# A change to a kernel

A Trainium2 kernel in raw Bass. Each change is traced through the code before it is run; then its result is given, and at the end why.

## The inputs

From the reference program:

~~~python
D_MODEL = 1024
BATCH = 1
SEQ = 256
DEPTH = 2
CTX_LEN = 256
GRID_W = 64
EPS = 1e-6
SSM_WIDTH = 512
SSM_GROUP = 16
SSM_GROUPS = SSM_WIDTH // SSM_GROUP
SSM_STATE = 64
DT_MIN = 0.001
DT_MAX = 0.1
RET_WIDTH = 512
RET_HEADS = 4
RET_HEAD_DIM = RET_WIDTH // RET_HEADS
RET_CHUNK = 128
ROPE_BASE = 10000.0
PEER_HEADS = 8
PEER_NKEYS = 128
PEER_EXPERTS = PEER_NKEYS * PEER_NKEYS
PEER_DKEY = 128
PEER_TOPK = 16
PEER_BLOCK = 128
IN_COLS = SSM_WIDTH + 4 * RET_WIDTH + 2 * D_MODEL
IN_SPLITS = (SSM_WIDTH, SSM_WIDTH + RET_WIDTH, SSM_WIDTH + 2 * RET_WIDTH,
             SSM_WIDTH + 3 * RET_WIDTH, SSM_WIDTH + 4 * RET_WIDTH,
             SSM_WIDTH + 4 * RET_WIDTH + D_MODEL)
kernel_name = "hybrid_s5_retention_peer_diffusion_trunk"
~~~

The reference program's inputs, by name, type and shape:

~~~text
x: float32 [1, 256, 1024]
c: float32 [1, 1024]
ctx: float32 [1, 256, 1024]
c_ctx: float32 [1024]
w_mod: float32 [2, 1024, 6144]
b_mod: float32 [2, 6144]
norm1_g: float32 [2, 1024]
norm2_g: float32 [2, 1024]
w_in: float32 [2, 1024, 4608]
ssm_B_re: float32 [2, 32, 64, 16]
ssm_B_im: float32 [2, 32, 64, 16]
ssm_C_re: float32 [2, 32, 16, 64]
ssm_C_im: float32 [2, 32, 16, 64]
ssm_D: float32 [2, 512]
ssm_lam_re_f: float32 [2, 32, 64]
ssm_lam_im_f: float32 [2, 32, 64]
ssm_log_dt_f: float32 [2, 32]
ssm_lam_re_b: float32 [2, 32, 64]
ssm_lam_im_b: float32 [2, 32, 64]
ssm_log_dt_b: float32 [2, 32]
w_ssm_glu: float32 [2, 512, 2048]
ret_decay_f: float32 [2, 4]
ret_decay_b: float32 [2, 4]
w_ret_up: float32 [2, 512, 1024]
w_out: float32 [2, 1024, 1024]
peer_w_q: float32 [2, 1024, 1024]
peer_sub_keys: float32 [2, 8, 2, 128, 64]
peer_u: float32 [2, 16384, 1024]
peer_v: float32 [2, 16384, 1024]
final_norm_g: float32 [1024]
~~~

## The kernel

This version passes the check below. Parts that the changes do not touch are left out, as marked.

~~~python
import math
from contextlib import ExitStack
import concourse.bass as bass
import numpy as np
from concourse import mybir
P = 128
DM = 1024
KD = DM // P
CTX, SEQ = 256, 256
TL = CTX + SEQ
DEPTH = 2
SSM = 512
# ... lines 13 to 17 left out
NH, NK, TOPK = 8, 128, 16
CANDS = TOPK + (TOPK - 1) * TOPK // 2
HALF = 64
RING = 4
SLOT = 2048
MOD_UNITS = 24
# ... lines 24 to 26 left out
MERGE_UNITS, OUT_UNITS, WQ_UNITS = 8, 4, 4
# ... lines 28 to 37 left out
N_BMOD, N_G, N_FG, N_LAM, N_DEC, N_D, N_C = 0, 96, 128, 136, 328, 344, 352
N_N = 368
# ... lines 40 to 45 left out
S_DT, S_TH, S_T0, S_T1, S_T2, S_COS, S_SIN, S_K = range(8, 16)
STAGES = [("mod", 0, 0)]
for _l in range(DEPTH):
    STAGES += [("norm1", _l, 0), ("front", _l, 0), ("s5", _l, 0), ("ret", _l, 0), ("merge", _l, 0)]
    for _h in ((1, 0) if _l < DEPTH - 1 else (1,)):
# ... lines 51 to 60 stand in the diff
        out[st] = base
        base += units_of(st)
    return out
BASE = first_units()
X_COUNT, _n = {}, 0
for _st in STAGES:
    X_COUNT[_st] = _n
    _n += OUT_UNITS if _st[0] == "merge" else _st[0] == "experts"
# ... lines 69 to 74 stand in the diff
    def __init__(self, eng, sem):
        self.eng, self.sem, self.n, self.extra = eng, sem, 0, None
    def value(self):
        return self.n if self.extra is None else self.extra + self.n
    def link(self, ins):
        self.mark(ins)
        self.eng.wait_ge(self.sem, self.value())
    def mark(self, ins):
        ins.then_inc(self.sem, 1)
# ... lines 84 to 89 left out
def build_program(nc, a, until=None):
    stages = STAGES if until is None else STAGES[:until]
    ctx = ExitStack()
    with ctx:
        def sb(name, shape, dt=F32, on=ctx):
            return on.enter_context(nc.sbuf_tensor(name, shape, dt))
        def sem(name):
            return ctx.enter_context(nc.semaphore(name))
        lend = ExitStack()
        xT = sb("xT", [P, KD, TL], on=lend)
# ... lines 100 to 103 left out
        ehi = sb("ehi", [P, 4, DM], F32R)
        cst = sb("cst", [P, C_N])
        par = sb("par", [P, N_N])
        s5p = sb("s5p", [P, 8, DEPTH * 2 * NT + 1])
        lg = sb("lg", [P, DEPTH * 2 * RH])
        modT = sb("modT", [P, DEPTH, 6, KD, 2])
# ... lines 110 to 117 left out
        hT = sb("hT", [P, KD, TL], on=mix)
# ... lines 119 to 122 left out
        qT, gT, gsT, grT = pj[:, 0:4, :], pj[:, 4:8, :], pj[:, 8:16, :], pj[:, 16:24, :]
        sub = ExitStack()
        mrow0 = sb("mrow0", [2, 6 * DM], on=sub)
        s5w = sb("s5w", [P, 8, DEPTH * 2 * NT], on=sub)
        s5k = sb("s5k", [P, DEPTH * 2 * NT], I32, on=sub)
# ... lines 128 to 133 stand in the diff
        phase = sb("phase", [P, 2, TL], on=sub)
        turns = sb("turns", [P, 2, TL], I32, on=sub)
        absp = sb("absp", [P, 2, TL], on=sub)
        tab = sb("tab", [P, 2, 2, TL], on=sub)
        bu = sb("bu", [P, 2, 2, TL], on=sub)
        rot = sb("rot", [P, 2, TL], on=sub)
        gst = sb("gst", [P, 2, 2, TL], on=sub)
        prod = sb("prod", [P, 2, 4, TL], on=sub)
        cpr = sb("cpr", [P, 2, 3, 4, 32], on=sub)
        ctmp = sb("ctmp", [P, 2, 4, 32], on=sub)
        sub.close()
        sub = ExitStack()
        decay = sb("decay", [P, RH, 2, 512], on=sub)
        dtmp = sb("dtmp", [P, RH, 512], on=sub)
        sd = sb("sd", [P, 2, 6, 256], on=sub)
        oT = sb("oT", [P, RH, TL], on=sub)
        osq = sb("osq", [P, RH, TL], on=sub)
        sub.close()
        sub = ExitStack()
        mT = sb("mT", [P, KD, TL], on=sub)
        sgb = sb("sgb", [P, 2, TL], on=sub)
        mt1 = sb("mt1", [P, 2, TL], on=sub)
        mt2 = sb("mt2", [P, 2, TL], on=sub)
        sub.close()
# ... lines 158 to 172 left out
        gate = sb("gate", [P, NK, 256], on=over)
# ... lines 174 to 178 left out
        mrow1 = sb("mrow1", [2, 6 * DM], on=over)
        qrT = sb("qrT", [P, NH, 256], on=over)
        keys = sb("keys", [P, NH, 256], on=over)
        sc = sb("sc", [P, 2, NH * 2, NK], on=over)
        sc2 = sb("sc2", [P, 4, NK], on=over)
# ... lines 184 to 198 left out
        yout = sb("yout", [P, 2, DM], on=over)
# ... lines 200 to 202 left out
        over.close()
        peer.close()
        ps = ctx.enter_context(nc.psum_tensor("ps", [P, 8, 512], F32))
        const_in = sem("const_in")
# ... lines 207 to 213 stand in the diff
        cond_ready, mod_row, mod_col, mod_done = sem("cond_ready"), sem("mod_row"), sem("mod_col"), sem("mod_done")
        s5_lam, s5_angle, s5_trig = sem("s5_lam"), sem("s5_angle"), sem("s5_trig")
        sq_ready, mean_ready, std_ready, h_ready = sem("sq_ready"), sem("mean_ready"), sem("std_ready"), sem("h_ready")
        h_scaled = sem("h_scaled")
        proj_out = sem("proj_out")
        bu_ready, bu_copied = sem("bu_ready"), sem("bu_copied")
        phase_ready, table_ready = sem("phase_ready"), sem("table_ready")
        g_ready, prod_ready, cprime_ready, readout = sem("g_ready"), sem("prod_ready"), sem("cprime_ready"), sem("readout")
        turned = sem("turned")
        turns_ready, y_out = sem("turns_ready"), sem("y_out")
        eq_ready, eq_times = sem("eq_ready"), sem("eq_times")
        hot_eq = sem("hot_eq")
        rope_ps, roped = sem("rope_ps"), sem("roped")
        decay_arg, decay_ready = sem("decay_arg"), sem("decay_ready")
        score_ps, sd_ready, o_ps, o_copied = sem("score_ps"), sem("sd_ready"), sem("o_ps"), sem("o_copied")
        osq_ready, omean_ready, ostd_ready, yr_ready, ys_ready = (
            sem("osq_ready"), sem("omean_ready"), sem("ostd_ready"), sem("yr_ready"), sem("ys_ready"))
        gates_on, sg_ready, m_ready, x_ready = sem("gates_on"), sem("sg_ready"), sem("m_ready"), sem("x_ready")
        qr_ready, score_out, score_ready = sem("qr_ready"), sem("score_out"), sem("score_ready")
        exp_in, exp_out, pick_ready, pick_ps, pick_col = (
            sem("exp_in"), sem("exp_out"), sem("pick_ready"), sem("pick_ps"), sem("pick_col"))
        hot_ready, gate_ps, gate_ready = sem("hot_ready"), sem("gate_ps"), sem("gate_ready")
        uhi_ready, ulo_ready, vhi_ready, vlo_ready = sem("uhi_ready"), sem("ulo_ready"), sem("vhi_ready"), sem("vlo_ready")
        a_ready, act_ready, w_ready, y_ready, y_col = (
            sem("a_ready"), sem("act_ready"), sem("w_ready"), sem("y_ready"), sem("y_col"))
        y_copied = sem("y_copied")
        fin_ready = sem("fin_ready")
# ... lines 241 to 247 left out
        def arrived(eng, u, i=None, per=0):
            n = 16 * (u // RING + 1)
            eng.wait_ge(unit_in[u % RING], n if i is None else i * (16 * per // RING) + n)
        def unit_used(eng, u, i=None, per=0):
            n = u // RING + 1
            eng.wait_ge(used[u % RING], n if i is None else i * (per // RING) + n)
        def slot(u, k, n):
            return ring[:, u % RING, 0:k * n].rearrange("p (k n) -> p k n", n=n)
        CREDIT = {s.name: n for s, n in ((readout, 2), (g_ready, 4), (phase_ready, 3), (table_ready, 2), (prod_ready, 2), (bu_copied, 1),
                                         (mod_row, 4), (gate_ready, 4), (gate_ps, 4), (w_ready, 2), (y_out, 1))}
        def count(eng, s, n):
            eng.wait_ge(s, n + CREDIT[s.name])
        def pool_turns(l):
            return layer_width(l)[0] > 0
        def layer_width(l):
            return (0, TL) if l < DEPTH - 1 else (CTX, TL)
        block = ctx.enter_context(nc.Block())
        @block.sync
        def _(sp):
            sp.dma_start(cst[:, :], a["consts"]).then_inc(const_in, 16)
            sp.dma_start(par[:, :], a["params"]).then_inc(const_in, 16)
            sp.dma_start(xT[:, :, :], a["x_t"]).then_inc(const_in, 16)
            def load(u, src, i=None, per=0):
                n = u // RING
                if i is None:
# ... lines 273 to 278 left out
            def stream(u, src, count):
                head = RING if u < RING else 0
                for k in range(head):
                    load(u + k, src[k])
                turns_ = (count - head) // RING
                with sp.Fori(0, turns_) as i:
                    for k in range(RING):
                        load(u + head + k, src[bass.ds(i * RING + (head + k), 1)].rearrange("o p n -> (o p) n"), i, RING)
            for st in stages:
                kind, l, h = st
                u = BASE[st]
                if kind == "mod":
                    stream(u, a["w_mod"][0], MOD_UNITS)
                elif kind == "front":
                    for k in range(FRONT_UNITS):
                        load(u + k, a["w_front"][l, k])
                    sp.wait_ge(h_ready, KD * (norms_before(("norm1", l, 0)) + 1))
                    sp.dma_start(mcst[:, :], a["mixer_consts"]).then_inc(mcst_in, 16)
                elif kind == "s5":
# ... lines 298 to 300 left out
                    with sp.Fori(1, S5_ITER) as i:
                        for k in (0, None, 1, 2):
                            if k is None:
# ... lines 304 to 308 left out
                elif kind == "merge":
                    stream(u, a["w_merge"][l], MERGE_UNITS)
                    stream(u + MERGE_UNITS, a["w_out"][l], OUT_UNITS)
                elif kind == "route":
# ... lines 313 to 320 stand in the diff
                    sp.wait_ge(fin_ready, KD)
                    sp.dma_start(a["out"], fout[:, :, :]).then_inc(stored, 16)
                    sp.wait_ge(stored, 16)
        @block.gpsimd
        def _(pool):
            for st in stages:
                kind, l, h = st
                if kind == "s5":
                    lo = layer_width(l)[0]
                    w = TL - lo
                    def turned_part(n, i):
                        count(pool, table_ready, i * 8 + (l * 33 + n + 1))
                        count(pool, bu_copied, i * 4 + (l * 16 + n // 2 + 1))
# ... lines 334 to 338 left out
                    def products(n, i):
                        d = n % 2
                        count(pool, readout, i * 8 + (l * 32 + n - 1))
# ... lines 342 to 353 left out
                    def turn(i, ahead):
                        for n in range(8):
                            count(pool, g_ready, i * 8 + (l * 32 + n + 1))
# ... lines 357 to 366 left out
                elif kind == "route":
                    p = passes_before(st)
                    pool.wait_ge(h_ready, KD * (norms_before(("norm2", l, h)) + 1))
                    pool.dma_start(a["x_scratch"], xT[:, :, :]).then_inc(x_held, 16)
                    for tb in range(2):
                        pool.wait_ge(eq_ready, 2 * p + tb + 1)
                        e4 = eq[:, tb, 0, :, :].rearrange("p (h k) a -> p h k a", h=NH)
                        t4 = topf[:, tb, 0::2, :].unsqueeze(2).to_broadcast([P, NH, TOPK, TOPK])
                        pool.tensor_tensor(e4, e4, t4, ALU.mult).then_inc(eq_times, 1)
                elif kind == "gates":
                    p = passes_before(st)
                    with pool.Fori(0, 16) as i:
                        for g in range(4):
                            pool.wait_ge(hot_eq, i * 4 + (64 * p + g + 1))
                            pool.wait_ge(x_held, 16 * (p + 1))
                            g_ = idxT[:, 2, bass.ds(i * 16 + 4 * g, 4)].unsqueeze(2).to_broadcast([P, 4, P])
                            o = hot[:, g, 1, :, :]
# ... lines 384 to 391 stand in the diff
            def mm(out, w, x, start, stop, **k):
                return pe.matmul(out, w, x, start=start, stop=stop, **k)
            def norm_mean(st, sqb, w):
                n = norms_before(st)
                for k in range(KD):
                    pe.wait_ge(sq_ready, KD * n + k + 1)
                    last = mm(ps[:, 7, 0:w], cst[:, C_ONES_D:C_ONES_D + P], sqb[:, k, :], k == 0, k == KD - 1)
                last.then_inc(mean_ready, 1)
# ... lines 400 to 406 stand in the diff
                        for c in range(KD):
# ... lines 408 to 426 stand in the diff
                elif kind == "final":
                    norm_mean(st, sq2, 256)
                elif kind == "front":
                    for k in range(FRONT_UNITS):
# ... lines 431 to 435 left out
                        if k in (2, 3):
                            for t in range(TL // P):
                                for j in range(2):
                                    for c in range(KD):
                                        last = mm(ps[:, b + t // 2, (t % 2) * 256 + j * P:(t % 2) * 256 + j * P + P],
                                                  hT[:, c, t * P:(t + 1) * P], w[:, j * KD + c, :], c == 0, c == KD - 1)
                        else:
                            for j in range(2):
                                for c in range(KD):
                                    if k + j == 0:
                                        pe.wait_ge(h_ready, KD * norms_before(("norm1", l, 0)) + c + 1)
                                    last = mm(ps[:, b + j, :], w[:, j * KD + c, :], hT[:, c, :], c == 0, c == KD - 1)
                        last.then_inc(used[(u + k) % RING], 1)
                elif kind == "s5":
# ... lines 450 to 453 left out
                    def drive(q, i):
                        count(pe, bu_copied, i * 4 + (l * 16 + q))
# ... lines 456 to 459 left out
                    def side(k, i):
# ... lines 461 to 465 left out
                        for j in range(2):
                            for c in range(KD):
                                last = mm(ps[:, b + j, 0:w_], w[:, j * KD + c, :], hT[:, c, lo:hi],
                                          c == 0, c == KD - 1)
                        last.then_inc(used[v % RING], 1)
                    def read(q, i):
                        for d in range(2):
                            n = 2 * q + d
                            count(pe, prod_ready, i * 8 + (l * 32 + n + 1))
# ... lines 475 to 481 left out
                    def turn(i, ahead):
                        side(0, i)
                        drive(3, i)
                        count(pe, y_out, i + 4 * l)
# ... lines 486 to 504 left out
                elif kind == "ret":
# ... lines 506 to 526 left out
                    for hd in range(RH):
# ... lines 528 to 530 left out
                        for t in range(4):
                            last = mm(ps[:, b + t // 2, (t % 2) * 256:(t % 2) * 256 + 256], kT[:, hd, t * P:(t + 1) * P],
                                      qT[:, hd, CTX:TL], True, True)
                        if lo == 0:
                            for t in range(2):
                                last = mm(ps[:, b + 2, t * 256:t * 256 + 256], kT[:, hd, t * P:(t + 1) * P],
                                          qT[:, hd, 0:CTX], True, True)
# ... lines 538 to 545 left out
                elif kind == "merge":
# ... lines 547 to 550 left out
                    for j in range(MERGE_UNITS):
# ... lines 552 to 562 left out
                    for j in range(OUT_UNITS):
                        v = u + MERGE_UNITS + j
# ... lines 565 to 573 left out
                elif kind == "route":
                    p = passes_before(st)
                    def queries(k):
                        arrived(pe, u + k)
                        if k >= 2:
                            pe.wait_ge(qr_ready, WQ_UNITS * p + k - 1)
                        w = slot(u + k, 2 * KD, P)
                        for j in range(2):
                            for c in range(KD):
                                if k + j == 0:
                                    pe.wait_ge(h_ready, KD * norms_before(("norm2", l, h)) + c + 1)
# ... lines 585 to 587 left out
                    def scores(k):
                        pe.wait_ge(qr_ready, WQ_UNITS * p + k + 1)
                        if k >= 2:
                            pe.wait_ge(score_ready, WQ_UNITS * p + k - 1)
# ... lines 592 to 595 left out
                        last.then_inc(score_out, 1)
                    queries(0)
                    pe.wait_ge(keys_in, 16 * (p + 1))
                    for k in range(1, WQ_UNITS):
                        queries(k)
# ... lines 601 to 609 stand in the diff
                            last = pe.transpose(ps[:, tb, k * P:(k + 1) * P], pick[:, tb, k, :], ident)
                    last.then_inc(pick_ps, 1)
                elif kind == "gates":
                    p = passes_before(st)
                    with pe.Fori(0, 16) as i:
                        for g in range(4):
                            count(pe, gate_ready, i * 4 + (64 * p + g - 3))
# ... lines 617 to 621 left out
                elif kind == "experts":
                    p = passes_before(st)
                    count(pe, gate_ready, 64 * (p + 1))
# ... lines 625 to 627 left out
                    def up(k, i):
                        v = u + k
                        pe.wait_ge(ulo_ready, i * RING + (NK * p + k + 1))
                        hi, lo_ = ehi[:, k % 2, :], elo[:, v % RING, 0:DM]
                        for c in range(KD):
                            s_ = slice(c * P, (c + 1) * P)
# ... lines 634 to 636 left out
                            last = mm(o, lo_[:, s_], h2h[:, c, :], False, c == KD - 1)
                        last.then_inc(a_ready, 1)
                    def down(k, i):
                        v = u + k
                        pe.wait_ge(vlo_ready, i * RING + (NK * p + k + 1))
                        count(pe, w_ready, i * RING + (NK * p + k + 1))
                        hi, lo_ = ehi[:, 2 + k % 2, :], elo[:, v % RING, DM:2 * DM]
                        for tb in range(2):
                            t_ = slice(tb * P, (tb + 1) * P)
                            for w_, val in ((wh, hi), (wh, lo_), (wl, hi)):
# ... lines 647 to 651 left out
                    with pe.Fori(0, NK // RING - 1) as i:
# ... lines 653 to 655 left out
                    for k in range(RING):
                        if k < RING - 1:
                            up(k + 1, NK // RING - 1)
                        down(k, NK // RING - 1)
# ... lines 660 to 669 left out
        def _(act):
            own = Chain(act, act_own)
            act.wait_ge(const_in, 48)
            def squares(st, sqb, lo, w):
                for k in range(KD):
                    act.activation(sqb[:, k, :], xT[:, k, lo:lo + w], ACT.Square).then_inc(sq_ready, 1)
            def stddev(st, rs, w):
                n = norms_before(st)
                act.wait_ge(mean_ready, n + 1)
                act.activation(rs[:, 0:w], ps[:, 7, 0:w], ACT.Sqrt, bias=eps).then_inc(std_ready, 1)
            def shifted(st, dst, w, lo, row):
                n = norms_before(st)
                for k in range(KD):
                    act.wait_ge(h_scaled, KD * n + k + 1)
                    for hf in range(w // 256):
                        side = hf if w > 256 else lo // CTX
                        d = dst[:, k, hf * 256:hf * 256 + 256]
                        last = act.activation(d, d, ACT.Identity, bias=modT[:, st[1], row, k, side:side + 1])
                    last.then_inc(h_ready, 1)
# ... lines 689 to 695 stand in the diff
                kind, l, h = st
# ... lines 697 to 702 stand in the diff
                    act.wait_ge(s5_angle, 1)
                    act.activation(sp_(S_R), sp_(S_T0), ACT.Exp)
# ... lines 705 to 721 stand in the diff
                        shifted(st, h2T, 256, CTX * h, 3)
                elif kind == "front":
                    for k in range(FRONT_UNITS):
                        unit_used(act, u + k)
# ... lines 726 to 734 left out
                elif kind == "s5":
# ... lines 736 to 738 left out
                    def whole(n, i):
                        count(act, phase_ready, i * 8 + (l * 33 + n - 1))
                        act.activation(turns[:, n % 2, :], mcst[:, M_T:M_T + TL], ACT.Copy, scale=lane(S_RHO, n, l, i)
                                       ).then_inc(turns_ready, 1)
                    def table(n, i):
                        d = n % 2
                        count(act, phase_ready, i * 8 + (l * 33 + n + 1))
                        count(act, prod_ready, i * 8 + (l * 32 + n - 1))
# ... lines 747 to 751 left out
                    def copy_drive(q, i):
                        act.wait_ge(bu_ready, i * 4 + (l * 16 + q + 1))
                        count(act, g_ready, i * 8 + (l * 32 + 2 * q - 2))
                        act.activation(bu[:, q % 2, :, :], ps[:, 4:6, :], ACT.Copy).then_inc(bu_copied, 1)
                    def turn(i, ahead):
                        for q in range(4):
# ... lines 758 to 761 left out
                            for n in (2 * q, 2 * q + 1):
                                whole(n + 2, i)
                                table(n + 1, i)
                                if n % 2 == 0 and q > 0:
                                    k = q - 1
                                    unit_used(act, u + 1 + k, i, 4)
# ... lines 768 to 779 left out
                elif kind == "ret":
# ... lines 781 to 796 left out
                    count(act, y_out, 4 * (l + 1))
# ... lines 798 to 800 left out
                elif kind == "merge":
# ... lines 802 to 804 left out
                    for j in range(MERGE_UNITS):
                        unit_used(act, u + j)
# ... lines 807 to 809 left out
                elif kind == "route":
                    p = passes_before(st)
                    def scores_out(k):
                        act.wait_ge(score_out, WQ_UNITS * p + k + 1)
# ... lines 814 to 816 left out
                    for k in range(WQ_UNITS):
                        unit_used(act, u + k)
                        act.activation(qrT[:, 2 * k:2 * k + 2, :],
                                       ps[:, k % 2, :].rearrange("p (a b) -> p a b", a=2), ACT.Copy).then_inc(qr_ready, 1)
# ... lines 821 to 828 stand in the diff
                    act.activation(idxT[:, :, :].rearrange("p k (b t) -> p b k t", b=2),
                                   ps[:, 0:2, 0:3 * P].rearrange("p b (k t) -> p b k t", k=3), ACT.Copy
                                   ).then_inc(pick_col, 1)
                elif kind == "gates":
                    p = passes_before(st)
                    with act.Fori(0, 16) as i:
                        for g in range(4):
                            count(act, gate_ps, i * 4 + (64 * p + g + 1))
                            src = ps[:, 4 + g, :].rearrange("p (t n) -> p n t", n=P)
                            act.activation(gate[:, :, bass.ds(i * 16 + 4 * g, 4)], src, ACT.Copy).then_inc(gate_ready, 1)
                elif kind == "experts":
                    p = passes_before(st)
                    def u_high(k, i):
                        arrived(act, u + k, i, RING)
                        if k >= 2 or not isinstance(i, int):
                            act.wait_ge(a_ready, i * RING + (NK * p + k - 1))
                        act.activation(ehi[:, k % 2, :], ring[:, (u + k) % RING, 0:DM], ACT.Copy).then_inc(uhi_ready, 1)
                    act.wait_ge(x_held, 16 * (p + 1))
                    u_high(0, 0)
                    u_high(1, 0)
                    def step(k, i, ahead):
                        act.wait_ge(a_ready, i * RING + (NK * p + k + 1))
                        count(act, w_ready, i * RING + (NK * p + k - 1))
                        act.activation(actT[:, k % 2, :], ps[:, 4 + k % 4, 0:256], ACT.Gelu).then_inc(act_ready, 1)
                        unit_used(act, u + k - 2, i, RING)
                        act.activation(ehi[:, 2 + k % 2, :], ring[:, (u + k) % RING, DM:2 * DM], ACT.Copy
# ... lines 855 to 857 left out
                    with act.Fori(0, NK // RING - 1) as i:
                        for k in range(RING):
                            step(k, i, True)
                    for k in range(RING):
                        step(k, NK // RING - 1, k < 2)
# ... lines 863 to 866 left out
        def _(dve):
            own = Chain(dve, dve_own)
            link = own.link
            v = nc.vector
# ... lines 871 to 880 stand in the diff
                        s_ = slice(hf * 256, hf * 256 + 256)
# ... lines 882 to 900 stand in the diff
                if kind == "mod":
                    v.memset(zeros[:, :], 0.0)
                    v.memset(s5p[:, :, DEPTH * 2 * NT:DEPTH * 2 * NT + 1], 0.0)
                    lr, li = par[:, N_LAM:N_LAM + 64], par[:, N_LAM + 64:N_LAM + 128]
# ... lines 905 to 909 left out
                    for part in (TP1, TP2, TP3):
                        link(v.scalar_tensor_tensor(sp_(S_TH), sp_(S_K), -part, sp_(S_TH), ALU.mult, ALU.add))
# ... lines 912 to 915 left out
                    link(v.scalar_tensor_tensor(sp_(S_RLO), sp_(S_RHI), -TP1, sp_(S_TH), ALU.mult, ALU.add))
                    link(v.scalar_tensor_tensor(sp_(S_RLO), sp_(S_RHI), -TP2, sp_(S_RLO), ALU.mult, ALU.add))
# ... lines 918 to 924 left out
                    link(v.tensor_scalar(sp_(S_COS), sp_(S_COS), -1.0, None, ALU.add))
                    link(v.tensor_tensor(sp_(S_T0), lr, lr, ALU.mult))
                    link(v.tensor_tensor(sp_(S_T1), li, li, ALU.mult))
                    link(v.tensor_tensor(sp_(S_T0), sp_(S_T0), sp_(S_T1), ALU.add))
                    link(v.reciprocal(sp_(S_T2), sp_(S_T0)))
                    link(v.tensor_tensor(sp_(S_T0), sp_(S_COS), lr, ALU.mult))
                    link(v.tensor_tensor(sp_(S_T1), sp_(S_SIN), li, ALU.mult))
                    link(v.tensor_tensor(sp_(S_T0), sp_(S_T0), sp_(S_T1), ALU.add))
                    link(v.tensor_tensor(sp_(S_BR), sp_(S_T0), sp_(S_T2), ALU.mult))
                    link(v.tensor_tensor(sp_(S_T0), sp_(S_SIN), lr, ALU.mult))
                    link(v.tensor_tensor(sp_(S_T1), sp_(S_COS), li, ALU.mult))
                    link(v.tensor_tensor(sp_(S_T0), sp_(S_T0), sp_(S_T1), ALU.subtract))
# ... lines 937 to 943 stand in the diff
                    normed(st, rs2, 256, h2T, CTX * h, lambda k, s: gain[:, l, 1, k, s:s + 1], h_scaled)
                    dve.wait_ge(h_ready, KD * (norms_before(st) + 1))
                    link(v.tensor_copy(h2h[:, :, :], h2T[:, :, :]))
                    v.tensor_tensor(h2l[:, :, :], h2T[:, :, :], h2h[:, :, :].bitcast(F32), ALU.subtract)
                elif kind == "final":
                    normed(st, rs2, 256, fout, CTX, lambda k, s: par[:, N_FG + k:N_FG + k + 1], fin_ready)
                elif kind == "s5":
# ... lines 951 to 954 left out
                    def phases(n, i):
# ... lines 956 to 958 left out
                        count(dve, table_ready, i * 8 + (l * 33 + n - 1))
                        link(v.scalar_tensor_tensor(phase[:, d, :], t, lane(S_RHI, n, l, i), turns[:, d, :], ALU.mult, ALU.subtract))
                        link(v.scalar_tensor_tensor(phase[:, d, :], t, lane(S_RLO, n, l, i), phase[:, d, :], ALU.mult, ALU.add))
                        v.tensor_scalar(phase[:, d, :], phase[:, d, :], 0.5, -0.5, ALU.min, ALU.max
                                        ).then_inc(phase_ready, 1)
                    def step(n, i):
                        q, d = n // 2, n % 2
                        phases(n + 1, i)
                        count(dve, table_ready, i * 8 + (l * 33 + n + 1))
                        count(dve, bu_copied, i * 4 + (l * 16 + q + 1))
                        count(dve, prod_ready, i * 8 + (l * 32 + n - 1))
# ... lines 970 to 982 left out
                        v.tensor_tensor(G[:, 0, :], G[:, 0, :], rot[:, 0, :], ALU.add)
# ... lines 984 to 986 left out
                        r = lane(S_R, n, l, i).to_broadcast([P, TL])
                        for c in range(2):
                            last = v.tensor_tensor_scan(G[:, c, :], r, G[:, c, :], 0.0, ALU.mult, ALU.add)
                        last.then_inc(g_ready, 1)
                    def c_prime(i):
                        arrived(dve, u, i, 4)
                        for d in range(2):
                            f = {k: s5p[:, k, bass.ds(i * 4 + (2 * l + d) * NT, 4)].unsqueeze(2).to_broadcast([P, 4, 32])
# ... lines 995 to 999 left out
                            v.tensor_tensor(cpr[:, d, 2, :, :], cpr[:, d, 2, :, :], ctmp[:, 1, :, :], ALU.add)
                            link(v.tensor_tensor(cpr[:, d, 0, :, :], cpr[:, d, 0, :, :], ctmp[:, 0, :, :], ALU.add))
                            last = v.tensor_scalar(cpr[:, d, 1, :, :], cpr[:, d, 0, :, :], -1.0, None, ALU.mult)
                        last.then_inc(cprime_ready, 1)
                    def take_y(m, after):
                        count(dve, readout, after)
                        uq = uT[:, m, lo:hi] if isinstance(m, int) else uT[:, m, lo:hi].rearrange("p o t -> p (o t)")
                        D = N_D + 4 * l
                        dq = par[:, D + m:D + m + 1] if isinstance(m, int) else par[:, bass.ds(m_reg[0] + (D - 1), 1)]
                        v.scalar_tensor_tensor(uq, uq, dq, ps[:, 6, 0:w_], ALU.mult, ALU.add).then_inc(y_out, 1)
# ... lines 1010 to 1027 left out
                elif kind == "ret":
# ... lines 1029 to 1042 left out
                    v.tensor_tensor(decay[:, :, 1, :], decay[:, :, 1, :], dtmp[:, :, :], ALU.add).then_inc(used[u % RING], 1)
                    for j, src in enumerate((qT, kT)):
# ... lines 1045 to 1050 left out
                        v.tensor_tensor(src[:, :, CTX:TL], src[:, :, CTX:TL], oT[:, :, 0:256], ALU.add).then_inc(roped, 1)
# ... lines 1052 to 1071 left out
                elif kind == "merge":
                    lo, hi = layer_width(l)
                    w_ = hi - lo
                    for j in range(MERGE_UNITS):
# ... lines 1076 to 1080 left out
                        v.tensor_tensor(mT[:, j, 0:w_], mt1[:, j % 2, 0:w_], mt2[:, j % 2, 0:w_], ALU.add).then_inc(m_ready, 1)
                    for j in range(OUT_UNITS):
                        unit_used(dve, u + MERGE_UNITS + j)
                        for t in range(2):
                            for side in range(lo // CTX, 2):
                                k = 2 * j + t
                                xs = xT[:, k, CTX * side:CTX * side + 256]
                                last = v.scalar_tensor_tensor(
                                    xs, ps[:, 2 * (j % 2) + t, CTX * side - lo:CTX * side - lo + 256],
                                    modT[:, l, 2, k, side:side + 1], xs, ALU.mult, ALU.add)
                        last.then_inc(x_ready, 1)
                elif kind == "route":
                    p = passes_before(st)
                    streams = [(tb, s_) for tb in range(2) for s_ in range(2)]
                    for hd in range(NH + 1):
                        key, sums = hd < NH, hd > 0
                        if key and hd % 2 == 0:
                            dve.wait_ge(score_ready, WQ_UNITS * p + hd // 2 + 1)
# ... lines 1099 to 1115 left out
                        if key:
                            for tb in range(2):
                                one, two = top[:, tb, 2 * hd, :], top[:, tb, 2 * hd + 1, :]
                                v.tensor_scalar(cand[:, tb, 0:TOPK], two, one[:, 0:1], None, ALU.add)
                                last = v.tensor_tensor(
                                    cand[:, tb, TOPK:CANDS].rearrange("p (a b) -> p a b", b=8),
                                    one[:, 1:TOPK].unsqueeze(2).to_broadcast([P, TOPK - 1, 8]),
                                    two[:, 0:8].unsqueeze(1).to_broadcast([P, TOPK - 1, 8]), ALU.add)
# ... lines 1124 to 1126 left out
                    link(v.tensor_copy(g3, b3[:, :, 0:1].to_broadcast([P, 2 * NH, TOPK])))
# ... lines 1128 to 1131 left out
                    link(v.tensor_scalar(placei[:, 0, :], place[:, :], -8.0, 0.0, ALU.add, ALU.max))
# ... lines 1133 to 1136 left out
                    link(v.scalar_tensor_tensor(place[:, :], ra, -8.0, place[:, :], ALU.mult, ALU.add))
                    link(v.tensor_tensor(rb, rb, place[:, :], ALU.add))
                    i16 = cst[:, C_I16:C_I16 + TOPK].unsqueeze(1).to_broadcast([P, NH * TOPK, TOPK])
                    for tb in range(2):
                        for s_ in range(2):
                            last = v.tensor_tensor(eq[:, tb, s_, :, :],
                                                   rank[:, s_, tb, :].unsqueeze(2).to_broadcast([P, NH * TOPK, TOPK]),
# ... lines 1144 to 1147 left out
                    for tb in range(2):
                        e4 = eq[:, tb, 1, :, :].rearrange("p (h k) a -> p h k a", h=NH)
                        t4 = topf[:, tb, 1::2, :].unsqueeze(2).to_broadcast([P, NH, TOPK, TOPK])
                        last = v.tensor_tensor(e4, e4, t4, ALU.mult)
                    link(last)
                    for tb in range(2):
                        v.tensor_reduce(pick[:, tb, 1, :], eq[:, tb, 1, :, :], AX_X, ALU.add)
                    dve.wait_ge(exp_out, p + 1)
                    link(v.tensor_reduce(ssum[:, :], b3, AX_X, ALU.add))
                    link(v.reciprocal(ssum[:, :], ssum[:, :]))
                    for tb in range(2):
                        v.tensor_tensor(pick[:, tb, 2, :].rearrange("p (h k) -> p h k", h=NH), best[:, tb, :, :],
                                        ssum[:, NH * tb:NH * tb + NH].unsqueeze(2).to_broadcast([P, NH, TOPK]), ALU.mult)
                    for tb in range(2):
# ... lines 1162 to 1169 stand in the diff
                    dve.wait_ge(x_held, 16 * (p + 1))
                    with dve.Fori(0, 16) as i:
                        for g in range(4):
                            count(dve, gate_ps, i * 4 + (64 * p + g - 3))
                            v.tensor_tensor(hot[:, g, :, :, :],
                                            iota.unsqueeze(1).unsqueeze(1).to_broadcast([P, 2, 4, P]),
                                            idxT[:, 0:2, bass.ds(i * 16 + 4 * g, 4)].unsqueeze(3).to_broadcast([P, 2, 4, P]),
                                            ALU.is_equal).then_inc(hot_eq, 1)
                elif kind == "experts":
                    p = passes_before(st)
                    def u_low(k, i):
                        dve.wait_ge(uhi_ready, i * RING + (NK * p + k + 1))
                        r = (u + k) % RING
                        v.tensor_tensor(elo[:, r, 0:DM], ring[:, r, 0:DM], ehi[:, k % 2, :].bitcast(F32), ALU.subtract
# ... lines 1184 to 1186 left out
                    def step(k, i, ahead):
                        dve.wait_ge(act_ready, i * RING + (NK * p + k + 1))
                        unit_used(dve, u + k - 2, i, RING)
# ... lines 1190 to 1195 left out
                        dve.wait_ge(vhi_ready, i * RING + (NK * p + k + 1))
                        r = (u + k) % RING
                        v.tensor_tensor(elo[:, r, DM:2 * DM], ring[:, r, DM:2 * DM], ehi[:, 2 + b, :].bitcast(F32),
# ... lines 1199 to 1201 left out
                    with dve.Fori(0, NK // RING - 1) as i:
                        own.loop(i, 2 * RING)
                        for k in range(RING):
                            step(k, i, True)
# ... lines 1206 to 1214 stand in the diff
                    last.then_inc(x_ready, 1)
def constants():
    c = np.zeros((P, C_N), np.float32)
    c[:, C_ID:C_ID + P] = np.eye(P)
    c[:, C_ONES_D:C_ONES_D + P] = 1.0 / DM
    c[:, C_ONES_H:C_ONES_H + P] = 1.0 / P
    c[:, C_IOTA:C_IOTA + P] = np.arange(P)
# ... lines 1222 to 1241 left out
def layouts(i):
# ... lines 1243 to 1249 left out
    out["w_mod"] = tiles(f("w_mod"), 1, 256).reshape(L, MOD_UNITS, P, 2048)
# ... lines 1251 to 1255 left out
    parts = [tiles(w, 1).reshape(L, 8, P, 512) for w in (glu[:, :, :DM], glu[:, :, DM:], up)]
    out["w_merge"] = np.concatenate(parts, 3)
    out["w_out"] = tiles(f("w_out"), 2).reshape(L, OUT_UNITS, P, 2048)
    out["w_q"] = tiles(f("peer_w_q"), 2).reshape(L, WQ_UNITS, P, 2048)
# ... lines 1260 to 1274 left out
    ut = f("peer_u").reshape(L, NK, NK, KD, P).transpose(0, 2, 4, 3, 1).reshape(L, NK, P, DM)
    vt = f("peer_v").reshape(L, NK, NK, DM).transpose(0, 2, 1, 3)
    out["experts"] = np.concatenate([ut, vt], 3)
    p = np.zeros((P, N_N), np.float32)
    col = lambda w, n: w.reshape(L, n, P).transpose(2, 0, 1).reshape(P, L * n)
    p[:, N_BMOD:N_BMOD + 96] = col(f("b_mod"), 48)
# ... lines 1281 to 1293 left out
def kernel(**inputs):
# ... lines 1295 to 1298 left out
    aps = {k: nc.dram_tensor(f"in_{k}", a.shape, F32, kind="ExternalInput").ap() for k, a in arrays.items()}
    aps["out"] = nc.dram_tensor("out_t", (P, KD, SEQ), F32, kind="ExternalOutput").ap()
    aps["x_scratch"] = nc.dram_tensor("x_scratch", (P, KD, TL), F32, kind="Internal").ap()
# ... lines 1302 to 1305 left out
~~~

## The check

Each version is built for the chip and then run in the instruction-level simulator with its race detector on. The run must end, and the outputs must be finite and agree with the reference within bounds. A version can fail by a data race, a semaphore race, a deadlock, NaN or inf, wrong values, a read of memory that it has not written, or a refusal by the build. The simulator fills memory that was never written with NaN and refuses most reads of bytes that still belong to an earlier tile.

## Change 1, to the kernel above

~~~diff
--- before.py
+++ after.py
@@ -51,10 +51,10 @@
         STAGES += [("norm2", _l, _h), ("route", _l, _h), ("gates", _l, _h), ("experts", _l, _h)]
 STAGES += [("final", 0, 1)]
 def next_mod(stage):
-    return stage == ("route", 0, 1)
+    return {("route", 0, 1): 0, ("route", 0, 0): 1}.get(stage)
 def units_of(stage):
     return {"mod": MOD_UNITS, "front": FRONT_UNITS, "s5": 4 * S5_ITER, "ret": DIST_UNIT,
-            "merge": MERGE_UNITS + OUT_UNITS, "route": WQ_UNITS + MOD_UNITS * next_mod(stage), "experts": NK}.get(stage[0], 0)
+            "merge": MERGE_UNITS + OUT_UNITS, "route": WQ_UNITS + MOD_UNITS // 2 * (next_mod(stage) is not None), "experts": NK}.get(stage[0], 0)
 def first_units():
     base, out = 0, {}
     for st in STAGES:
@@ -69,6 +69,8 @@
 S5_LINKS = 36
 def passes_before(st):
     return [s for s in STAGES if s[0] == "norm2"].index(("norm2", st[1], st[2]))
+def passes_done(st):
+    return sum(s[0] == "experts" for s in STAGES[:STAGES.index(st)])
 def norms_before(st):
     return [s for s in STAGES if s[0] in ("norm1", "norm2", "final")].index(st)
 class Chain:
@@ -128,6 +130,7 @@
         sub.close()
         sub = ExitStack()
         sq1 = sb("sq1", [P, KD, TL], on=sub)
+        sb("rows_space", [P, 3 * DM], on=sub)
         rs1 = sb("rs1", [P, TL], on=sub)
         sub.close()
         sub = ExitStack()
@@ -207,7 +210,8 @@
         unit_in = [sem(f"unit_in{s}") for s in range(RING)]
         keys_in = sem("keys_in")
         mcst_in = sem("mcst_in")
-        x_held, x_back = sem("x_held"), sem("x_back")
+        x_held = sem("x_held")
+        x_low_back, x_half_back, x_back = sem("x_low_back"), sem("x_half_back"), sem("x_back")
         stored = sem("stored")
         used = [sem(f"used{s}") for s in range(RING)]
         dve_own, act_own = sem("dve_own"), sem("act_own")
@@ -313,8 +317,9 @@
                     stream(u, a["w_q"][l], WQ_UNITS)
                     sp.wait_ge(h_ready, KD * (norms_before(("norm2", l, h)) + 1))
                     sp.dma_start(keys[:, :, :], a["keys"][l]).then_inc(keys_in, 16)
-                    if next_mod(st):
-                        stream(u + WQ_UNITS, a["w_mod"][l + 1], MOD_UNITS)
+                    half = next_mod(st)
+                    if half is not None:
+                        stream(u + WQ_UNITS, a["w_mod"][l + 1, MOD_UNITS // 2 * half:MOD_UNITS // 2 * (half + 1)], MOD_UNITS // 2)
                 elif kind == "experts":
                     stream(u, a["experts"][l], NK)
                 elif kind == "final":
@@ -384,8 +389,13 @@
                             pool.tensor_tensor(o, o, g_, ALU.mult).then_inc(hot_ready, 1)
                 elif kind == "experts":
                     p = passes_before(st)
+                    lo_, up_ = slice(0, KD // 2), slice(KD // 2, KD)
+                    mine, other = slice(CTX * h, CTX * h + 256), slice(CTX - CTX * h, CTX - CTX * h + 256)
+                    pool.wait_ge(a_ready, NK * (p + 1))
+                    pool.dma_start(xT[:, lo_, :], a["x_scratch"][:, lo_, :]).then_inc(x_low_back, 16)
                     pool.wait_ge(y_ready, p + 1)
-                    pool.dma_start(xT[:, :, :], a["x_scratch"]).then_inc(x_back, 16)
+                    pool.dma_start(xT[:, up_, mine], a["x_scratch"][:, up_, mine]).then_inc(x_half_back, 16)
+                    pool.dma_start(xT[:, up_, other], a["x_scratch"][:, up_, other]).then_inc(x_back, 16)
         @block.tensor
         def _(pe):
             pe.wait_ge(const_in, 48)
@@ -400,7 +410,7 @@
             def mod_rows(u, l, first, n, bank):
                 with pe.Fori(0, n // RING) as i:
                     for k in range(RING):
-                        v = u + first + k
+                        v = u + k
                         arrived(pe, v, i, RING)
                         count(pe, mod_row, i * RING + (l * MOD_UNITS + first + k - 3))
                         w = slot(v, KD, 256)
@@ -408,19 +418,20 @@
                             last = mm(ps[0:2, bank + k, 0:256], par[:, N_C + 2 * c:N_C + 2 * c + 2], w[:, c, :],
                                       c == 0, c == KD - 1)
                         last.then_inc(used[v % RING], 1)
-            def mod_columns(l, row, bank):
-                count(pe, mod_row, (l + 1) * MOD_UNITS)
-                for c in range(6 * KD):
+            def mod_columns(l, s0, s1, row, bank):
+                count(pe, mod_row, l * MOD_UNITS + MOD_UNITS // 6 * s1)
+                for c in range(s0 * KD, s1 * KD):
                     last = mm(ps[:, bank, 2 * c:2 * c + 2], row[0:2, c * P:(c + 1) * P], ident[0:2, 0:2], True, True)
                 last.then_inc(mod_col, 1)
             for st in stages:
                 kind, l, h = st
                 u = BASE[st]
                 if kind == "mod":
+                    norm_mean(("norm1", 0, 0), hT, TL)
                     pe.wait_ge(cond_ready, 1)
                     mod_rows(u, 0, 0, MOD_UNITS, 0)
-                    mod_columns(0, mrow0, 4)
-                elif kind == "norm1":
+                    mod_columns(0, 0, 6, mrow0, 4)
+                elif kind == "norm1" and l:
                     norm_mean(st, sq1, TL)
                 elif kind == "norm2":
                     norm_mean(st, sq2, 256)
@@ -601,9 +612,10 @@
                         scores(k - 1)
                     scores(WQ_UNITS - 1)
                     pe.wait_ge(score_ready, WQ_UNITS * (p + 1))
-                    if next_mod(st):
-                        mod_rows(u + WQ_UNITS, l + 1, 0, MOD_UNITS, 4)
-                        mod_columns(l + 1, mrow1, 2)
+                    half = next_mod(st)
+                    if half is not None:
+                        mod_rows(u + WQ_UNITS, l + 1, MOD_UNITS // 2 * half, MOD_UNITS // 2, 4)
+                        mod_columns(l + 1, 3 * half, 3 * half + 3, mrow1, 2)
                     pe.wait_ge(pick_ready, p + 1)
                     for tb in range(2):
                         for k in range(3):
@@ -689,7 +701,7 @@
             def mod_rows(u, row, first, n, bank):
                 with act.Fori(0, n // RING) as i:
                     for k in range(RING):
-                        unit_used(act, u + first + k, i, RING)
+                        unit_used(act, u + k, i, RING)
                         act.activation(row[0:2, bass.ds(i * (256 * RING) + 256 * (first + k), 256)],
                                        ps[0:2, bank + k, 0:256], ACT.Copy).then_inc(mod_row, 1)
             for st in stages:
@@ -697,6 +709,7 @@
                 u = BASE[st]
                 if kind == "mod":
                     act.activation(par[:, N_C:N_C + 16], par[:, N_C:N_C + 16], ACT.Silu).then_inc(cond_ready, 1)
+                    squares(("norm1", 0, 0), hT, 0, TL)
                     own.link(act.activation(lg[:, :], par[:, N_DEC:N_DEC + 16], ACT.Exp))
                     own.link(act.activation(lg[:, :], lg[:, :], ACT.Copy, scale=-1.0))
                     act.activation(sp_(S_DT), par[:, N_LAM + 128:N_LAM + 192], ACT.Exp).then_inc(s5_lam, 1)
@@ -705,17 +718,19 @@
                     act.activation(sp_(S_SIN), sp_(S_T1), ACT.Sin)
                     act.activation(sp_(S_COS), sp_(S_T2), ACT.Sin, scale=-1.0,
                                    bias=cst[:, C_HPI:C_HPI + 1]).then_inc(s5_trig, 1)
+                    stddev(("norm1", 0, 0), rs1, TL)
                     mod_rows(u, mrow0, 0, MOD_UNITS, 0)
                 elif kind == "norm1":
                     if l:
                         act.wait_ge(x_ready, X_COUNT[st])
-                    else:
-                        act.wait_ge(mod_done, 1)
-                    squares(st, sq1, 0, TL)
-                    stddev(st, rs1, TL)
+                        act.wait_ge(x_back, 16 * passes_done(st))
+                        squares(st, sq1, 0, TL)
+                        stddev(st, rs1, TL)
                     shifted(st, hT, TL, 0, 0)
                 elif kind == "norm2" or kind == "final":
                     act.wait_ge(x_ready, X_COUNT[st])
+                    if passes_done(st):
+                        act.wait_ge(x_back, 16 * passes_done(st))
                     squares(st, sq2, CTX * h, 256)
                     stddev(st, rs2, 256)
                     if kind == "norm2":
@@ -821,8 +836,9 @@
                         if k:
                             scores_out(k - 1)
                     scores_out(WQ_UNITS - 1)
-                    if next_mod(st):
-                        mod_rows(u + WQ_UNITS, mrow1, 0, MOD_UNITS, 4)
+                    half = next_mod(st)
+                    if half is not None:
+                        mod_rows(u + WQ_UNITS, mrow1, MOD_UNITS // 2 * half, MOD_UNITS // 2, 4)
                     act.wait_ge(exp_in, p + 1)
                     act.activation(best[:, :, :, :], best[:, :, :, :], ACT.Exp).then_inc(exp_out, 1)
                     act.wait_ge(pick_ps, p + 1)
@@ -871,10 +887,12 @@
             dve.wait_ge(const_in, 48)
             for s_ in (readout, g_ready, phase_ready, table_ready, prod_ready, bu_copied, mod_row, gate_ready, gate_ps, w_ready, y_out):
                 dve.sem_inc(s_, CREDIT[s_.name])
+            def inverted(st, rs, w):
+                dve.wait_ge(std_ready, norms_before(st) + 1)
+                link(v.reciprocal(rs[:, 0:w], rs[:, 0:w]))
             def normed(st, rs, w, dst, lo, gains, done):
-                n = norms_before(st)
-                dve.wait_ge(std_ready, n + 1)
-                link(v.reciprocal(rs[:, 0:w], rs[:, 0:w]))
+                if st != ("norm1", 0, 0):
+                    inverted(st, rs, w)
                 for k in range(KD):
                     for hf in range(w // 256):
                         side = hf if w > 256 else lo // CTX
@@ -882,19 +900,20 @@
                         last = v.scalar_tensor_tensor(dst[:, k, s_], xT[:, k, lo + hf * 256:lo + hf * 256 + 256],
                                                       gains(k, side), rs[:, s_], ALU.mult, ALU.mult)
                     last.then_inc(done, 1)
-            def mod_tables(l, bank):
-                dve.wait_ge(mod_col, l + 1)
-                b = par[:, N_BMOD + 48 * l:N_BMOD + 48 * l + 48].unsqueeze(2).to_broadcast([P, 48, 2])
-                link(v.tensor_tensor(modT[:, l, :, :, :].rearrange("p s k c -> p (s k) c"),
-                                     ps[:, bank, 0:96].rearrange("p (a c) -> p a c", c=2), b, ALU.add))
-                for n in range(2):
+            def mod_tables(l, s0, s1, bank):
+                n_done = 1 if l == 0 else 2 * l + s0 // 3
+                dve.wait_ge(mod_col, n_done)
+                b = par[:, N_BMOD + 48 * l + KD * s0:N_BMOD + 48 * l + KD * s1].unsqueeze(2).to_broadcast([P, KD * (s1 - s0), 2])
+                link(v.tensor_tensor(modT[:, l, s0:s1, :, :].rearrange("p s k c -> p (s k) c"),
+                                     ps[:, bank, 2 * KD * s0:2 * KD * s1].rearrange("p (a c) -> p a c", c=2), b, ALU.add))
+                for n in range(s0 // 3, s1 // 3):
                     g = par[:, N_G + 16 * l + 8 * n:N_G + 16 * l + 8 * n + 8].unsqueeze(2).to_broadcast([P, 8, 2])
                     link(v.tensor_scalar(gain[:, l, n, :, :], modT[:, l, 3 * n + 1, :, :], 1.0, None, ALU.add))
                     last = v.tensor_tensor(gain[:, l, n, :, :], gain[:, l, n, :, :], g, ALU.mult)
-                    if n == 0:
+                    if 3 * n + 3 < s1:
                         link(last)
                 last.then_inc(mod_done, 1)
-                dve.wait_ge(mod_done, l + 1)
+                dve.wait_ge(mod_done, n_done)
             for st in stages:
                 kind, l, h = st
                 u = BASE[st]
@@ -937,7 +956,8 @@
                     link(v.tensor_tensor(sp_(S_BI), sp_(S_T0), sp_(S_T2), ALU.mult))
                     link(v.tensor_scalar(sp_(S_NBR), sp_(S_BR), -1.0, None, ALU.mult))
                     link(v.tensor_scalar(sp_(S_NBI), sp_(S_BI), -1.0, None, ALU.mult))
-                    mod_tables(0, 4)
+                    inverted(("norm1", 0, 0), rs1, TL)
+                    mod_tables(0, 0, 6, 4)
                 elif kind == "norm1":
                     normed(st, rs1, TL, hT, 0, lambda k, s: gain[:, l, 0, k, s:s + 1], h_scaled)
                 elif kind == "norm2":
@@ -1162,8 +1182,9 @@
                         dve.wait_ge(eq_times, 2 * p + tb + 1)
                         last = v.tensor_reduce(pick[:, tb, 0, :], eq[:, tb, 0, :, :], AX_X, ALU.add)
                     last.then_inc(pick_ready, 1)
-                    if next_mod(st):
-                        mod_tables(l + 1, 2)
+                    half = next_mod(st)
+                    if half is not None:
+                        mod_tables(l + 1, 3 * half, 3 * half + 3, 2)
                 elif kind == "gates":
                     p = passes_before(st)
                     dve.wait_ge(pick_col, p + 1)
@@ -1206,9 +1227,11 @@
                         own.end(NK // RING - 1)
                     for k in range(RING):
                         step(k, NK // RING - 1, k < 2)
-                    dve.wait_ge(x_back, 16 * (p + 1))
+                    dve.wait_ge(x_low_back, 16 * (p + 1))
                     dve.wait_ge(y_col, p + 1)
                     for k in range(KD):
+                        if k == KD // 2:
+                            dve.wait_ge(x_half_back, 16 * (p + 1))
                         xs = xT[:, k, CTX * h:CTX * h + 256]
                         last = v.scalar_tensor_tensor(xs, ps[:, 4 + k // 2, (k % 2) * 256:(k % 2) * 256 + 256],
                                                       modT[:, l, 5, k, h:h + 1], xs, ALU.mult, ALU.add)
~~~

### Trace

1. Hunks in order.
 - `next_mod`/`units_of`: route(0,1) and route(0,0) each take 4+12 units.
 - `passes_done`: a new count.
 - `rows_space`: 12 KiB between `sq1` and `rs1`, so `rs1` moves.
 - Semaphores `x_low_back` and `x_half_back` are added.
 - SP: streams 12 units of `w_mod` per half.
 - Pool experts: three return DMAs into `xT` instead of one.
 - PE: `mod_rows` without `first` in the unit; `mod_columns` by rows s0..s1; the first norm's mean moves into "mod" and reads `hT`, into bank 7.
 - ACT: squares into `hT` and `stddev` to `rs1` in "mod"; `x_back` waits; the `mod_done` wait is removed.
 - DVE: `inverted` split out; `mod_tables` by halves; split waits at the end of experts.

2. Units. 24 units in one route become 12 in two. 4+12 = 16 is a multiple of RING, so the unit-to-slot pattern keeps its phase. SP loads `u + WQ_UNITS + k` for 12/4 = 3 trips (head is 0 because u is large). PE and ACT now use `v = u + k` with `arrived(pe, v, i, RING)` and `unit_used(act, u + k, i, RING)`, so half 1 also starts at its own unit 0. Keeping `first` there would have pointed 12 units too far; it is gone on both engines. The tests are `half is not None`, so half 0 is not lost as falsy.

3. `mod_row` counts. Layer 0 ends at 24. Half 0: PE waits 24+4i+k-3 plus the credit of 4 that DVE adds; `mod_columns` waits 24+4*3 = 36. Half 1: 24+12+4i+k-3, first trip 33..36, middle trip 37..40, last 41..44, then 24+24 = 48. ACT emits exactly 12 per half. Row offsets: half 1 writes 1024i+256(12+k), columns 3072..6143; `mod_columns` reads c = 24..47, the same columns. Half 0 covers 0..3071. Each half reads only what its own route wrote, so anything laid over `mrow1` between the two routes does no harm.

4. `mod_col` and `mod_done`. `n_done` is 1, then 2+0 = 2, then 2+1 = 3; PE increments `mod_col` once per call, DVE `mod_done` once per call. For l = 0, n = 0 gives 3 < 6 and links; n = 1 carries `mod_done`. For a half the single n carries it. The bias slice has 24 columns, `ps[:, bank, 48*half : 48*half+48]` has 24 pairs, and `modT[:, l, s0:s1]` has 3*8 pairs. `gain` n = 1 needs row 4, written by half 1. All consistent.

5. Does route(0,0) now write banks 4..7 while an earlier reader is live? Before this change no experts pass preceded `mod_rows`. The experts of h = 1 end with DVE reading `ps[:, 4 + k // 2, ...]`, whose last instruction increments `x_ready`. ACT waits `x_ready` in norm2, then gives `sq_ready`, which PE waits for in `norm_mean` before route. DVE's reads are ordered. Bank 7 in norm2 is read by ACT; `std_ready`, DVE, `h_scaled`, `h_ready` lead back to PE's queries. After `mod_rows`, the gates' PE writes to 4..7 follow the `mod_row` wait for 48, so ACT's reads have ended. Bank 2 follows the full `score_ready` wait. Does ACT's `mrow1` write meet an old tile's reader? ACT passed `x_ready` first, which DVE gave after its gate work and after `y_col`. Closed.

6. First norm in "mod". ACT, past `const_in` 48, writes squares of `xT` into `hT`. PE waits `sq_ready` 1..8, writes bank 7, and increments `mean_ready`. ACT waits 1, writes `rs1`, increments `std_ready`. DVE waits 1 and inverts. `mod_rows` uses banks 0..3 and columns use bank 4, so bank 7 is untouched. A cycle? PE's mean needs only ACT's squares, which stand before any ACT wait on DVE; ACT's `stddev` needs that mean and, through the preceding trig work, DVE's angles; DVE waits for `std_ready` after its trig work. No cycle.

7. `hT` reuse. DVE's `normed` writes `hT` after `inverted` waited on `std_ready`, hence after PE's reads of the squares, so no WAR. ACT's missing `mod_done` wait: `shifted` waits `h_scaled`, which DVE gives after its own `dve.wait_ge(mod_done, n_done)`; `modT` is safe. PE skips norm1 at l = 0, and ACT and DVE skip the same parts, so `sq_ready`, `mean_ready` and `std_ready` still rise 8, 1 and 1 per norm.

8. Does `rs1` now meet `mrow0`? Bytes of the first `sub`: `mrow0` 0..24576, `s5w` 8*64*4 = 2048 to 26624, `s5k` 256 to 26880. `rs1` starts at 16384+12288 = 28672 and ends at 30720: disjoint, so `stddev` before `mod_rows` is safe. Other users of this offset: the s5 `sub` already reaches well beyond 30 KiB, so the peak does not grow. `rot` lies at 28672..36864 by the order phase, turns, absp, tab, bu (4+4+4+8+8 KiB); its size is 4 KiB, so the end is 32768 rather than 36864. Its writes come after `normed`'s reads on DVE, with `h_scaled` and `h_ready` between. In layer 1 ACT writes `rs1` after `x_ready` and `x_back` 32, beyond every peer access.

9. The early return of `xT`. Lines 100 to 103, which close `lend`, are left out; the printed waits on `x_held` by ACT before `u_high`, and by DVE before `hot`, show that `ehi` and `hot` share `xT`'s bytes. With `ehi` at `xT`'s start, both 16 KiB, `ehi[:, 0:2, :]` is 8192 bytes, equal to `xT[:, 0:4, :]`. Can the low DMA overwrite live `ehi`? `a_ready` = 128(p+1) comes on PE's last `up`, which waited `ulo_ready`; DVE's `u_low` read and ACT's write precede that. `down` uses `ehi[:, 2 + k % 2]` only, the upper 8192 bytes, returned after `y_ready`. `hot` was last read by PE in gates, earlier in PE order. Closed on the printed sizes.

10. Readers of the returned parts. DVE waits `x_low_back` for k = 0..3 and `x_half_back` at k = 4, touching only `mine`. The other columns of the upper half land under `x_back`. Next reader: norm2(0,0), ACT waits 16*1; norm1 of layer 1 waits 32; final waits 48. DVE reads later through `std_ready`. ACT sees the low half through `x_ready`, since DVE waited for it. Every semaphore has one DMA in flight and waits for the full 16, which the Trainium skill (DMA page) gives as the only value meaning the data landed.

11. `x_scratch`. The next save waits `h_ready`, which follows ACT's `x_back` wait and DVE's two waits, so all three reads of the scratch have ended. The DMAs are plain copies issued from Pool, with partitions in dim 0 on the SBUF side; legal.

12. Nothing found fails. The riskiest new access is the low-half DMA into `ehi`'s bytes while `down` still runs, closed by `pool.wait_ge(a_ready, NK * (p + 1))` and the 8192-byte split. What stays uncertain is the layout in the left-out lines. The forecast is a pass.

Verdict before the run: it passes the check (chance of passing: 87 in 100).

### Result

The version passed the check.

## Why change 1 passed

A near version failed with a data race:

~~~text
RaceCondition: Single-core race (core 0)
READ(xT) without proper synchronization with prior op WRITE(xT) that updates x_back to 16, but this READ only waited on x_back >= 0. The prior op is SDMA packets on SWDGE queue 0 (qPoolDynamic) engines 0,1,2,3,4,5,6,7,8,9,10,11,12,13,14,15 (#3 on engine 0).
Prior Instruction I-853 :  PL DMACopy out=[dt.float32@xT_set+2048:[[4096, 128], [512, 4], [1, 256]]] in=[dt.float32@x_scratch_set+2048:[[4096, 128], [512, 4], [1, 256]]] queue=qPoolDynamic mode=Copy oob_is_err=True cce_op=AluOpType.bypass single_packet=False ant_dge_precooked=False  update:S[x_back]+=16
[cut]
~~~

From that version to this one:

~~~diff
--- before.py
+++ after.py
@@ -70,4 +70,6 @@
 def passes_before(st):
     return [s for s in STAGES if s[0] == "norm2"].index(("norm2", st[1], st[2]))
+def passes_done(st):
+    return sum(s[0] == "experts" for s in STAGES[:STAGES.index(st)])
 def norms_before(st):
     return [s for s in STAGES if s[0] in ("norm1", "norm2", "final")].index(st)
@@ -722,4 +724,5 @@
                     if l:
                         act.wait_ge(x_ready, X_COUNT[st])
+                        act.wait_ge(x_back, 16 * passes_done(st))
                         squares(st, sq1, 0, TL)
                         stddev(st, rs1, TL)
@@ -727,4 +730,6 @@
                 elif kind == "norm2" or kind == "final":
                     act.wait_ge(x_ready, X_COUNT[st])
+                    if passes_done(st):
+                        act.wait_ge(x_back, 16 * passes_done(st))
                     squares(st, sq2, CTX * h, 256)
                     stddev(st, rs2, 256)
@@ -1231,5 +1236,4 @@
                         last = v.scalar_tensor_tensor(xs, ps[:, 4 + k // 2, (k % 2) * 256:(k % 2) * 256 + 256],
                                                       modT[:, l, 5, k, h:h + 1], xs, ALU.mult, ALU.add)
-                    dve.wait_ge(x_back, 16 * (p + 1))
                     last.then_inc(x_ready, 1)
 def constants():
~~~

The easiest place to break is the last return DMA, `xT[:, up_, other]`, because DVE never waits for it. DVE's last instruction raises `x_ready` after waiting, among the three return DMAs, only for `x_low_back` and `x_half_back`. The next reader of the other columns is ACT's `squares`, and `act.wait_ge(x_back, 16 * passes_done(st))` holds it: 16 before norm2 of (0, 0) and 32 before norm1 of layer 1. Final waits for 48, though it reads only columns 256 to 511, which are `mine` for h = 1.

The near version lacked those waits. It had `dve.wait_ge(x_back, 16 * (p + 1))` placed between the last `scalar_tensor_tensor` and `last.then_inc(x_ready, 1)`. The increment belongs to the instruction already issued, so the wait held back neither that instruction nor `x_ready`, and ACT could go on.

The message fits. `xT_set+2048` with `[512, 4], [1, 256]` is k = 4 to 7, columns 0 to 255: the `other` half when h = 1, with `x_back` going to 16 in the first pass. The read "only waited on x_back >= 0". The reader is cut off; likely it is ACT's `squares` in norm2 of (0, 0).

The deciding rule comes from code and message: in this kernel a reader of the returned columns needs a wait that covers the DMA's full increment. The Trainium skill's DMA page says likewise that only the full 16 means the data landed.

On a chip. No chip run of this version is shown, and a pass in the simulator leaves that open.

The trace in hindsight. The forecast was right. Step 10 decided it: it followed the other columns of the upper half to their next readers and found the waits 16, 32 and 48, which recount correctly. Step 12 ranked the low-half DMA as the greater risk; the near version's run shows the `x_back` path failing when ACT does not wait for it. Step 10 is wrong on one harmless point: final reads only columns 256 to 511, so it is not a reader of the `other` columns of the last pass. Step 8 first gives the end of `rot` as 36864 and corrects it to 32768 in the same sentence. Step 9 rests on an inferred layout, since the lines that place `ehi` and `hot` over `xT` are left out; its sizes, 8192 bytes each, recount. Step 5's remark on what lies over `mrow1` also rests on left-out lines. The pass settles both doubts for the simulator only.

To carry over. When one return DMA is split over several semaphores, follow each part to its next reader on every engine and find a wait for that part's full count. A wait issued after an instruction does not delay that instruction's own increment, even if `then_inc` is written below the wait.
